# Transformer layer with gated recurrence, convolution and product-key experts

A Trainium2 kernel in Tile, and a series of changes to it. Each change is traced through the code, then its result is given.

The kernel normalises and modulates 1024 tokens, projects them with matmuls split into high and low parts, runs a 31-tap convolution over all of them and a gated recurrence over 512-token chunks, and then sends tokens to product-key experts by dense passes and by gathered rows. Secondary work is written as generators in `Side` queues, and `tick` advances these at set rates between groups of matmuls. Vector instructions that `side` emits in a `tick` receive an ordering edge to `beats[0]`, an earlier vector instruction of the main stream. Before the dense passes PSUM is shared by the rotating pools `acc` and `hps` and two single banks, while `line()` hands out `gt` tiles from `gat0` and `gat1` in turn. Order comes from tracked reads and writes of tiles and from slots, which a tile receives at its first write in the code order of its tag.

## The inputs

The reference program's inputs, by name, type and shape:

~~~text
x: float32 [1, 1024, 1024]
c: float32 [1, 1024]
ada_w: float32 [1, 1024, 6144]
ada_b: float32 [1, 6144]
norm1_g: float32 [1, 1024]
w_in: float32 [1, 1024, 8192]
lb_logits: float32 [2, 1024]
hg_norm_g: float32 [1, 1024]
w_a: float32 [1, 1024, 1024]
conv_w: float32 [1, 31, 1024]
conv_b: float32 [1, 1024]
conv_ln_g: float32 [1, 1024]
conv_ln_b: float32 [1, 1024]
w_b: float32 [1, 1024, 1024]
w_out: float32 [1, 1024, 1024]
norm2_g: float32 [1, 1024]
peer_wq: float32 [1, 1024, 2048]
peer_keys: float32 [1, 8, 2, 128, 128]
peer_u: float32 [1, 16384, 1024]
peer_v: float32 [1, 16384, 1024]
final_g: float32 [1024]
~~~

## The kernel

This version passes the check below. Parts that the changes do not touch are left out, as marked.

~~~python
from collections import deque
from contextlib import ExitStack
import numpy as np
import concourse.bass as bass
from concourse import mybir
F32 = mybir.dt.float32
F32R = mybir.dt.float32r
BF16 = mybir.dt.bfloat16
I32 = mybir.dt.int32
U32 = mybir.dt.uint32
AF = mybir.ActivationFunctionType
OP = mybir.AluOpType
AX = mybir.AxisListType
PSUM = bass.MemoryType.PSUM
P = 128
S = 1024
D = 1024
KB = D // P
EPS = 1e-6
TAPS = 31
HALO = TAPS - 1
HEADS = 8
TOPK = 16
NKEYS = 128
T = 512
NB = T // P
CHUNKS = S // T
PASSES = [([0, 1, 2], 3), ([4, 5, 6], 2)]
WIDE = 3
DENSE = [b for bs, nu in PASSES for b in bs[:nu]]
MIXED = [b for bs, nu in PASSES for b in bs[nu:]]
GATHERED = [3, 7]
IGRP = 8
TG = 16
LAG = 2
AHEAD = 2
RATE_PICK = 0.6
RATE_GATHER = 0.2
HASTE = 1.05
LATER = 300
SOONER = 300
REC_BUFS = 2
NORM_RATE = 0.5
NORM_AT = 1
REC_RATE = 2.5
GL_BUFS = 4
BEATS = 2
GAT_BUFS = 3
GAT_MORE = 3
VRAW = 3
TAP_RATE = 0.9
ADA_RATE = 0.15
ROWS = [TOPK // (a + 1) for a in range(TOPK)]
NCAND = sum(ROWS)
LEVELS = [64, 32, 16, 8, 4, 2]
NEG = -3.0e38
LBMIN = 2.0 ** -63
SEL = 4
def bcast_row(ap, n):
    return bass.AP(tensor=ap.tensor, offset=ap.offset, ap=[[0, P], [1, n]])
class Side:
    def __init__(self):
        self.jobs = []
    def start(self, gen, rate):
        self.jobs.append([gen, rate, 0.0, 0])
        return self.jobs[-1]
    def tick(self, tc=None, later=0):
        if tc:
            tc.cur_priority += later
        for job in list(self.jobs):
            job[2] += job[1]
            while job[2] >= 1:
                job[2] -= 1
                job[3] += 1
                if next(job[0], self) is self:
                    self.jobs.remove(job)
                    break
        if tc:
            tc.cur_priority -= later
    def drain(self, n=None):
        while self.jobs and n != 0:
            for _ in self.jobs.pop(0)[0]:
                pass
            n = n and n - 1
    def until(self, ready):
        while not ready():
            for job in list(self.jobs):
                next(job[0], None)
def layer_kernel(tc, a, out):
    def tile_pool(name, bufs, **kw):
        return tc.tile_pool(name=name, bufs=bufs, reuse_waits="tile", **kw)
    nc = tc.nc
    side, rec, norm = Side(), Side(), Side()
    taps, due = deque(), [0.0]
    def work_taps(n):
        while n and taps:
            f, *args = taps.popleft()
            f(*args)
            n -= 1
    beats, seen = deque(maxlen=BEATS), [0]
    def tick():
        code = nc.cur_bb.bb.instructions
        n = len(code)
        for i in range(n - 1, seen[0] - 1, -1):
            if code[i].engine == mybir.EngineType.DVE:
                beats.append(code[i].name)
                break
        side.tick(tc, LATER)
        if len(beats) == BEATS:
            for ins in code[n:]:
                if ins.engine == mybir.EngineType.DVE:
                    tc.add_manual_dep(ins, beats[0], mybir.DependencyInfo(
                        mybir.DependencyClass.NoSync, mybir.DependencyReason.DATA), reason="pace")
        rec.tick(tc, -SOONER)
        norm.tick(tc, -SOONER)
        due[0] = min(due[0] + TAP_RATE, 2.0)
        work_taps(int(due[0]))
        due[0] -= int(due[0])
        seen[0] = len(code)
    ctx = ExitStack()
    with ctx:
        def pool(name, bufs, space=None, right=False):
            kw = {"space": space} if space else {}
            if right:
                kw["side"] = "right"
            return ctx.enter_context(tile_pool(name=name, bufs=bufs, **kw))
        const = pool("const", 1)
        dram = pool("dram", 1, bass.MemoryType.DRAM)
        small = pool("small", 2)
        ctx_gps = ctx.enter_context(ExitStack())
        spare = [ctx_gps.enter_context(tile_pool(name="gps", bufs=1, space=PSUM, side="right"))]
        turn = [0, 0]
        def bank():
            turn[0] += 1
            return spare[turn[0] % len(spare)].tile([P, 4, P], F32, name="gps")
        def cload(name, shape, dt=F32, where=const):
            t = where.tile(shape, dt, name=name)
            nc.sync.dma_start(t, a[name])
            return t
# ... lines 140 to 145 left out
        lmask = const.tile([P, len(LEVELS) + 1, 64], mybir.dt.int8, name="lmask8")
        with tile_pool(name="mask", bufs=1) as mp:
            nc.vector.tensor_copy(lmask, cload("lmask", [P, len(LEVELS) + 1, 64], I32, mp))
        meanw = const.tile([P, P], F32, name="meanw")
        nc.vector.memset(meanw, 1.0 / D)
        state = const.tile([P, HEADS, P], F32, name="state")
        nc.vector.memset(state, 0.0)
        def rstd_of(ssq, n, scale, tag):
            m = small.tile([P, n], F32, name=tag + "m")
            nc.vector.tensor_scalar(m, ssq, scale, EPS, op0=OP.mult, op1=OP.add)
            t = small.tile([P, n], F32, name=tag + "t")
            r = small.tile([P, n], F32, name=tag + "r")
# ... lines 158 to 166 left out
        lb = const.tile([P, KB], F32, name="lb")
        lbc = const.tile([P, KB], F32, name="lbc")
        lmx = small.tile([P, KB], F32, name="lmx")
        le = small.tile([P, 2, KB], F32, name="le")
# ... lines 171 to 179 left out
        rows = dram.tile([8, D], F32, name="rows")
        SH1, A1, G1, SH2, A2, G2 = range(6)
        def ada(js, cols=None):
            with tile_pool(name="ada", bufs=2, side="right") as ap_:
                cT = cload("cT", [P, KB], where=ap_)
                cs = ap_.tile([P, KB], F32, name="cs", bufs=1)
                nc.scalar.activation(cs, cT, AF.Sigmoid)
                nc.vector.tensor_mul(cs, cs, cT)
                csb = ap_.tile([P, KB, P], F32, name="csb", bufs=1)
                nc.vector.tensor_copy(csb, cs[:, :, None].to_broadcast([P, KB, P]))
                for j in js:
                    v, hf = divmod(j, 2)
                    hs = slice(512 * hf, 512 * hf + 512)
                    b = ap_.tile([P, 512], F32, name="adab")
                    nc.sync.dma_start(b, bcast_row(a["ada_b"][512 * j:512 * j + 512], 512))
                    if v in (A1, A2):
                        g = ap_.tile([P, 512], F32, name="adag")
                        nc.sync.dma_start(g, bcast_row(a["norm1_g" if v == A1 else "norm2_g"][hs], 512))
                    ps = bank().rearrange("p x i -> p (x i)")
                    for kh in range(2):
                        w = ap_.tile([P, 4, 512], F32, name="adaw", bufs=3 if cols else 2)
                        nc.sync.dma_start(w, a["ada_w"][j][:, 4 * kh:4 * kh + 4])
                        for k in range(4):
                            nc.tensor.matmul(ps, csb[:, 4 * kh + k], w[:, k], start=kh + k == 0, stop=kh + k == 4)
                        yield
                    r = ap_.tile([P, 512], F32, name="adar")
                    nc.vector.tensor_add(r, ps, b)
                    if v in (A1, A2):
                        nc.vector.scalar_tensor_tensor(r, r, 1.0, g, op0=OP.add, op1=OP.mult)
                    if cols:
                        ps = bank()
                        for x in range(4):
                            nc.tensor.transpose(ps[:, x], r[:, P * x:P * x + P], ident)
                        nc.vector.tensor_copy(cols[v][:, 4 * hf:4 * hf + 4], ps[:, :, 0])
                    else:
                        nc.sync.dma_start(rows[v:v + 1, hs], r[0:1])
        def row(where, i, name, bufs=1):
            t = where.tile([P, D], F32, name=name, bufs=bufs)
            nc.sync.dma_start(t, bcast_row(rows[i], D))
            return t
        def split(hi, lo, src):
            nc.scalar.activation(hi, src, AF.Copy)
            nc.vector.tensor_sub(lo, src, hi.bitcast(F32))
        def transpose_split(pp, src, hi, lo, b):
            for k0 in range(0, KB, 4):
                ps = pp.tile([P, 4, P], F32, name="hps")
                for k in range(4):
                    nc.tensor.transpose(ps[:, k], src[:, P * (k0 + k):P * (k0 + k + 1)], ident)
                d = (slice(None), slice(k0, k0 + 4), slice(P * b, P * b + P))
                split(hi[d], lo[d], ps)
        h1d = dram.tile([S, D], F32, name="h1d")
        u2d = dram.tile([S, D], F32, name="u2d")
        mbd = dram.tile([P, KB, S], F32, name="mbd")
        sgd = dram.tile([P, KB, S], F32, name="sgd")
        cvd = dram.tile([P, KB, S], F32, name="cvd")
        ogd = dram.tile([P, KB, S], F32, name="ogd")
        u2s = dram.tile([len(PASSES), 2, P, KB, P * WIDE], F32, name="u2s")
        wd = dram.tile([S // TG, P, NKEYS, TG], F32, name="wd")
        GQ, GF, GI, GG, GCA, GCB, GGA, GGB = range(8)
        class Mm:
            def __init__(self, mc, plan):
                self.wp = mc.enter_context(tile_pool(name="wp", bufs=4))
                self.acc = mc.enter_context(tile_pool(name="acc", bufs=3, space=PSUM))
                self.hps = mc.enter_context(tile_pool(name="hps", bufs=3, space=PSUM))
                spare.append(mc.enter_context(tile_pool(name="gpx", bufs=1, space=PSUM)))
                mc.callback(spare.pop)
                self.plan = deque(plan)
                self.ready = deque()
                self.ahead = False
            def prepare(self):
                if self.plan:
# ... lines 251 to 253 left out
                    for k in range(2):
                        raw = self.wp.tile([P, 4, 256], F32, name="raw", bufs=2)
                        nc.sync.dma_start(raw, a[name][i][:, 4 * k:4 * k + 4])
                        hi = self.wp.tile([P, 4, 256], F32R, name="whi")
                        lo = self.wp.tile([P, 4, 256], F32R, name="wlo")
                        split(hi, lo, raw)
                        r.append((hi, lo))
                    self.ready.append((name, i, r))
                    tc.cur_priority += SOONER
            def weights(self, name, i):
# ... lines 264 to 269 left out
            def mm3(self, ps, l, r, step):
                for k in range(KB):
# ... lines 272 to 274 left out
                    if k % step == step - 1:
                        tick()
                if self.ahead:
                    self.ahead = False
                    self.prepare()
            def feat(self, w, m, act):
                s = slice(P * m, P * m + P)
                ps = self.acc.tile([P, T], F32, name="acc")
                self.mm3(ps, lambda i, k: w[k // 4][i][:, k % 4, s],
                         lambda i, k: act[i][k] if isinstance(act[i], list) else act[i][:, k], 2)
                return ps
            def tok(self, ws, bs, act):
                ps = self.acc.tile([P, 2, 256], F32, name="acc")
                for x, (w, b) in enumerate(zip(ws, bs)):
                    s = slice(P * b, P * b + P)
                    self.mm3(ps[:, x], lambda i, k: act[i][:, k, s], lambda i, k: w[k // 4][i][:, k % 4], 4)
                return ps
        def normed(M, where, raw):
            for b in range(S // P):
                xt = where.tile([P, D], F32, name="xt", bufs=2)
                nc.sync.dma_start(xt, a["x"][P * b:P * b + P])
                xn = where.tile([P, D], F32, name="xn", bufs=2)
                ssq = small.tile([P, 1], F32, name="ssq")
# ... lines 298 to 300 left out
                for k0 in range(0, KB, 4):
                    ps = M.hps.tile([P, 4, P], F32, name="hps")
# ... lines 303 to 305 left out
        def modulate(raw, u, cols):
            for c in range(CHUNKS):
                for k in range(KB):
                    t = raw[:, k, T * c:T * c + T]
                    nc.vector.tensor_scalar(t, t, cols[A1][:, k:k + 1], cols[SH1][:, k:k + 1],
                                            op0=OP.mult, op1=OP.add)
                    split(u[c][0][:, k], u[c][1][:, k], t)
        def gate(M, where, u, sec, g, dst):
            wg = M.weights("w_in", 4 * sec + g)
            sg = where.tile([P, 2, S], F32, name="sgo")
            for m in range(2):
                for c in range(CHUNKS):
                    nc.scalar.activation(sg[:, m, T * c:T * c + T], M.feat(wg, m, u[c]), AF.Sigmoid)
            nc.sync.dma_start(dst[:, 2 * g:2 * g + 2], sg)
        def conv_in(M, cp, u, g):
            wb = M.weights("w_in", 4 * GCB + g)
            sg = cp.tile([P, 2, S], F32, name="sg")
            for m in range(2):
                for c in range(CHUNKS):
                    nc.scalar.activation(sg[:, m, T * c:T * c + T], M.feat(wb, m, u[c]), AF.Sigmoid)
            wa = M.weights("w_in", 4 * GCA + g)
            for m in range(2):
                while len(taps) > TAPS * (GL_BUFS - 1):
                    work_taps(1)
                gl = cp.tile([P, HALO + S], F32, name="gl", bufs=GL_BUFS)
                nc.gpsimd.memset(gl[:, :HALO], 0.0)
                for c in range(CHUNKS):
                    ts = slice(T * c, T * c + T)
                    nc.vector.tensor_mul(gl[:, HALO + T * c:HALO + T * c + T], M.feat(wa, m, u[c]), sg[:, m, ts])
                ys = []
                for j in range(TAPS):
                    taps.append((tap, cp, gl, ys, 2 * g + m, j))
        def tap(cp, gl, ys, cb, j):
            if j == 0:
                ys.append(cp.tile([P, S], F32, name="y", bufs=2))
# ... lines 341 to 347 left out
        def conv_norm(M, cp, c, ch):
            cv = []
            for k in range(KB):
                cv.append(cp.tile([P, T], F32, name="cv", bufs=KB + 1))
                nc.sync.dma_start(cv[k], cvd[:, k, T * c:T * c + T])
            ch += [], []
            yield
            ps = M.hps.tile([P, T], F32, name="hps")
            for k in range(KB):
                nc.tensor.matmul(ps, meanw, cv[k], start=k == 0, stop=k == KB - 1)
            mean = cp.tile([P, T], F32, name="mean")
            nc.scalar.activation(mean, ps, AF.Copy)
            yield
            ps = M.hps.tile([P, T], F32, name="hps")
            for k in range(KB):
                nc.vector.tensor_sub(cv[k], cv[k], mean)
                sq = cp.tile([P, T], F32, name="sq", bufs=2)
                nc.scalar.activation(sq, cv[k], AF.Square)
                nc.tensor.matmul(ps, meanw, sq, start=k == 0, stop=k == KB - 1)
                yield
            vv = cp.tile([P, T], F32, name="sq", bufs=2)
            nc.vector.tensor_scalar(vv, ps, EPS, None, op0=OP.add)
            rs = mean
            nc.scalar.activation(rs, vv, AF.Ln)
            nc.scalar.activation(rs, rs, AF.Exp, scale=-0.5)
            yield
            nc.vector.tensor_mul(vv, vv, rs)
            nc.vector.tensor_mul(vv, vv, rs)
            nc.vector.tensor_scalar(vv, vv, -0.5, 1.5, op0=OP.mult, op1=OP.add)
            nc.vector.tensor_mul(rs, rs, vv)
            for k in range(KB):
                y = cv[k]
                nc.vector.scalar_tensor_tensor(y, y, vecs[:, 1, k:k + 1], rs, op0=OP.mult, op1=OP.mult)
                sq = cp.tile([P, T], F32, name="sq", bufs=2)
                nc.scalar.activation(sq, y, AF.Sigmoid, bias=vecs[:, 2, k:k + 1])
                nc.vector.scalar_tensor_tensor(y, y, vecs[:, 2, k:k + 1], sq, op0=OP.add, op1=OP.mult)
                ch[0].append(cp.tile([P, T], F32R, name=f"chi{k}"))
                ch[1].append(cp.tile([P, T], F32R, name="cv", bufs=KB + 1))
                split(ch[0][k], ch[1][k], y)
                yield
        def conv_out(M, cp, c, ch):
            for g in range(4):
                wy = M.weights("w_b", g)
                for m in range(2):
                    d = mbd[:, 2 * g + m, T * c:T * c + T]
                    sg = cp.tile([P, T], F32, name="sgb")
                    nc.sync.dma_start(sg, d)
                    nc.vector.tensor_mul(sg, M.feat(wy, m, ch), sg)
                    nc.sync.dma_start(d, sg)
        def merge(M, where, c, mg):
            ts = slice(T * c, T * c + T)
            with tile_pool(name="mgt", bufs=2) as mt:
                og = ([mt.tile([P, T], F32R, name=f"oghi{k}", bufs=1) for k in range(KB)], [])
                raw = [mt.tile([P, T], F32, name="oglo", bufs=KB + 1) for _ in range(KB)]
                for k in range(KB):
                    nc.sync.dma_start(raw[k], ogd[:, k, ts])
                for k in range(KB):
                    og[1].append(mt.tile([P, T], F32R, name="oglo", bufs=KB + 1))
                    split(og[0][k], og[1][k], raw[k])
                for g in range(4):
                    wy = M.weights("w_a", g)
                    for m in range(2):
                        k = 2 * g + m
                        sg = mt.tile([P, T], F32, name="sg2")
                        nc.sync.dma_start(sg, sgd[:, k, ts])
                        mb = mt.tile([P, T], F32, name="mb")
                        nc.sync.dma_start(mb, mbd[:, k, ts])
                        nc.vector.tensor_mul(sg, M.feat(wy, m, og), sg)
                        nc.vector.tensor_add(sg, sg, mb)
                        split(mg[0][:, k], mg[1][:, k], sg)
        def out_norm(M, c, mg, u2):
            with tile_pool(name="on", bufs=2) as mt:
                grow, arow, shrow = (row(mt, v, f"row{v}") for v in (G1, A2, SH2))
                h = mt.tile([P, NB, D], F32, name="h", bufs=1)
                ssq = [small.tile([P, 2], F32, name=f"ssq{b}") for b in range(NB)]
                last = None
                def turn(b, un):
                    transpose_split(M.hps, un, u2[0], u2[1], b)
                    gb = NB * c + b
                    for n, (blocks, nu) in enumerate(PASSES):
# ... lines 428 to 432 left out
                for p in range(2):
                    ws = [M.weights("w_out", 2 * p), M.weights("w_out", 2 * p + 1)]
                    cs = slice(512 * p, 512 * p + 512)
                    for b in range(NB):
                        r = slice(T * c + P * b, T * c + P * b + P)
                        xt = mt.tile([P, 512], F32, name="xr")
# ... lines 439 to 456 left out
        def project(M, hp, g, u):
            q = hp.tile([P, 2, T], F32, name="q", bufs=2)
            w = M.weights("w_in", 4 * GQ + g)
            for m in range(2):
                nc.scalar.activation(q[:, m], M.feat(w, m, u), AF.Copy)
            f = hp.tile([P, 2, T], F32, name="f", bufs=2)
            w = M.weights("w_in", 4 * GF + g)
            for m in range(2):
                nc.scalar.activation(f[:, m], M.feat(w, m, u), AF.Sigmoid)
                h = 2 * g + m
                nc.vector.tensor_scalar(f[:, m], f[:, m], lbc[:, h:h + 1], lb[:, h:h + 1], op0=OP.mult, op1=OP.add)
            v = hp.tile([P, NB, 256], F32, name="v", bufs=2)
            w = M.weights("w_in", 4 * GI + g)
            for b in range(0, NB, 2):
                nc.scalar.activation(v[:, b:b + 2], M.tok((w, w), (b, b + 1), u), AF.Copy)
            zg = hp.tile([P, NB, 256], F32, name="zg", bufs=2)
            w = M.weights("w_in", 4 * GG + g)
            for b in range(0, NB, 2):
                ps = M.tok((w, w), (b, b + 1), u)
                nc.scalar.activation(zg[:, b:b + 2], ps, AF.Sigmoid)
                nc.vector.tensor_mul(zg[:, b:b + 2], ps, zg[:, b:b + 2])
            return q, f, v, zg
        def recurs(M, hp, c, u, between):
            scanm = hp.tile([P, P], F32, name="scanm")
            nc.vector.memset(scanm, 1.0)
            for g in range(4):
                z = project(M, hp, g, u)
                rec.drain()
                rec.start(recur(M, hp, g, c, z, scanm), REC_RATE)
                between(g)
        def recur(M, hp, g, c, z, scanm):
            q, f, v, zg = z
            shape = [P, 2, T]
            bc = hp.tile(shape, F32, name="bc")
            e = hp.tile(shape, F32, name="e", bufs=REC_BUFS)
            k = hp.tile(shape, F32, name="k")
# ... lines 493 to 499 left out
            sc = hp.tile([P, 2, NB, P], F32, name="sc")
            def ch(t, m, b):
                return t[:, m, P * b:P * b + P]
            for m in range(2):
                ps = M.hps.tile([P, NB, P], F32, name="hps")
                for b in range(NB):
                    nc.tensor.matmul(ps[:, b], ch(k, m, b), ch(q, m, b), start=True, stop=True)
                yield
                nc.vector.tensor_mul(sc[:, m], ps, ident[:, None, :].to_broadcast([P, NB, P]))
            for li, h in reversed(list(enumerate(LEVELS + [1]))):
                e = hp.tile(shape, F32, name="e", bufs=REC_BUFS)
                qk = hp.tile(shape, F32, name="qk", bufs=REC_BUFS)
# ... lines 512 to 529 left out
                ps = M.hps.tile([P, 2, NB, 64], F32, name="hps")
                second = qk.rearrange("p m (b g x) -> p m b g x", g=64 // h, x=2 * h)
                for m in range(2):
                    for b in range(NB):
                        nc.tensor.matmul(ps[:, m, b].rearrange("p (g x) -> p g x", x=h), ch(qk, m, b),
                                         second[:, m, b, :, h:], start=True, stop=True)
                    yield
# ... lines 537 to 542 left out
            e = hp.tile(shape, F32, name="e", bufs=REC_BUFS)
            qk = hp.tile(shape, F32, name="qk", bufs=REC_BUFS)
# ... lines 545 to 548 left out
            el = small.tile([P, 2, NB], F32, name="el")
# ... lines 550 to 556 left out
            for m in range(2):
                ps = M.hps.tile([P, NB, P], F32, name="hps")
                for b in range(NB):
                    nc.tensor.transpose(ps[:, b], ch(e, m, b), ident)
                nc.scalar.activation(kt[:, m], ps, AF.Copy)
            o = q.rearrange("p m t -> p (m t)").rearrange("p (b c) -> p b c", c=256)
            for m in range(2):
                h = 2 * g + m
                ps = M.hps.tile([P, NB, P], F32, name="hps")
                for b in range(NB):
                    vb = v[:, b, P * m:P * m + P]
                    nc.tensor.matmul(ps[:, b], sc[:, m, b], vb, start=True, stop=False)
                    nc.tensor.matmul(ps[:, b], ch(qk, m, b), state[:, h], start=False, stop=True)
                    pu = M.hps.tile([P, P], F32, name="hps")
                    nc.tensor.matmul(pu, kt[:, m, b], vb, start=True, stop=True)
# ... lines 572 to 576 left out
            hrow = hp.tile([P, 256], F32, name="hrow")
# ... lines 578 to 580 left out
            ssq = small.tile([P, 2 * NB], F32, name="hssq")
# ... lines 582 to 587 left out
            for _ in range(6):
                yield
            yield from recur_end(M, hp, g, o, c)
        def recur_end(M, hp, g, o, c):
            for m in range(2):
                ps = M.hps.tile([P, NB, P], F32, name="hps")
                for b in range(NB):
                    nc.tensor.transpose(ps[:, b], o[:, b, P * m:P * m + P], ident)
                yield
                og = hp.tile([P, T], F32, name="og")
                nc.scalar.activation(og, ps.rearrange("p b t -> p (b t)"), AF.Copy)
                nc.sync.dma_start(ogd[:, 2 * g + m, T * c:T * c + T], og)
        def topk(vals, idx, src, work):
            nc.vector.max(vals[:, 0:8], src)
            nc.vector.max_index(idx[:, 0:8], vals[:, 0:8], src)
            nc.vector.match_replace(work, vals[:, 0:8], src, NEG)
            nc.vector.max(vals[:, 8:16], work)
            nc.vector.max_index(idx[:, 8:16], vals[:, 8:16], work)
        def ask(M, c, u2):
            with tile_pool(name="ask", bufs=2, side="right") as rt:
                keys = rt.tile([P, 2 * HEADS, NKEYS], F32, name="keys", bufs=1)
                nc.sync.dma_start(keys, a["keysT"])
                sv = [peer.tile([P, 2 * HEADS, TOPK], F32, name=f"sv{b}") for b in range(NB)]
                si = [peer.tile([P, 2 * HEADS, TOPK], mybir.dt.uint16, name=f"si{b}") for b in range(NB)]
                for h in range(HEADS):
                    w = M.weights("wq", h)
                    for m in range(2):
                        l = 2 * h + m
                        qt = rt.tile([P, T], F32, name="qt")
                        nc.scalar.activation(qt, M.feat(w, m, u2), AF.Copy)
                        ps = M.hps.tile([P, NB, P], F32, name="hps")
                        for b in range(NB):
                            nc.tensor.matmul(ps[:, b], qt[:, P * b:P * b + P], keys[:, l], start=True, stop=True)
                        st = rt.tile([P, NB, P], F32, name="st")
                        nc.scalar.activation(st, ps, AF.Copy)
                        for b in range(NB):
                            wk = rt.tile([P, P], F32, name="wk")
                            topk(sv[b][:, l], si[b][:, l], st[:, b], wk)
                return {NB * c + b: (sv[b], si[b]) for b in range(NB)}
        def own(b):
            return b if b in GATHERED else b % NB
        def select(sp, b, sv, si):
            n = HEADS * TOPK
            tab = sp.tile([P, 2, TOPK, SEL * TOPK], BF16, name="tab")
            for x in range(2):
                nc.scalar.activation(tab[:, x], tri[:, x, :, None].to_broadcast([P, TOPK, SEL * TOPK]), AF.Copy)
            fi = sp.tile([P, 2 * HEADS, TOPK], BF16, name="fi")
            nc.vector.tensor_copy(fi, si)
            s4 = sv.rearrange("p (h x) k -> p h x k", x=2)
            cand = sp.tile([P, HEADS, NCAND], F32, name="cand")
# ... lines 638 to 647 left out
            ts = sp.tile([P, HEADS, TOPK], F32, name="ts")
            pos = sp.tile([P, HEADS, TOPK], U32, name="pos")
            for h in range(HEADS):
                wk = sp.tile([P, NCAND], F32, name="wk2", bufs=2)
                topk(ts[:, h], pos[:, h], cand[:, h], wk)
                yield
            tx = sp.tile([P, HEADS, TOPK], F32, name="tx")
            nc.vector.tensor_sub(tx, ts, ts[:, :, 0:1].to_broadcast([P, HEADS, TOPK]))
            nc.scalar.activation(ts, tx, AF.Exp)
            pf = sp.tile([P, n], BF16, name="pf")
            nc.vector.tensor_copy(pf, pos.rearrange("p h k -> p (h k)"))
            yield
            ij = peer.tile([P, 2, n], F32, name=f"ij{own(b)}")
            m = SEL * TOPK
            f4 = fi.rearrange("p (h x) k -> p x k h", x=2)
            def rows(v):
                return v[:, None, :].to_broadcast([P, TOPK, m])
            def lookup(dst, one, x, hs):
                ix = sp.tile([P, TOPK, SEL, TOPK], BF16, name="ix")
                nc.scalar.activation(ix, f4[:, x, :, hs, None].to_broadcast([P, TOPK, SEL, TOPK]), AF.Copy)
                ix = ix.rearrange("p a h k -> p a (h k)")
                nc.vector.tensor_mul(ix, one, ix)
                total(dst, ix)
            def total(dst, v):
                for w in (8, 4, 2):
                    nc.vector.tensor_add(v[:, :w], v[:, :w], v[:, w:2 * w])
                nc.vector.tensor_add(dst, v[:, 0], v[:, 1])
            for x in range(HEADS // SEL):
                hs = slice(SEL * x, SEL * x + SEL)
                cs = slice(m * x, m * x + m)
                ge = sp.tile([P, TOPK + 1, m], BF16, name="ge")
                nc.vector.memset(ge[:, TOPK], 0.0)
                nc.vector.tensor_tensor(ge[:, :TOPK], rows(pf[:, cs]), tab[:, 0], op=OP.is_ge)
                one = sp.tile([P, TOPK, m], BF16, name="one")
# ... lines 682 to 684 left out
                col = sp.tile([P, m], BF16, name="col")
# ... lines 686 to 693 left out
            sm = small.tile([P, HEADS], F32, name="sm")
            nc.vector.tensor_reduce(sm, ts, axis=AX.X, op=OP.add)
            nc.vector.reciprocal(sm, sm)
            gate = peer.tile([P, HEADS, TOPK], F32, name=f"gate{own(b)}")
# ... lines 698 to 700 left out
        def numbers(ij):
            n = HEADS * TOPK
            ei = gats[0].tile([P, n], I32, name="ei", bufs=2)
            ef = gats[0].tile([P, n], F32, name="ef", bufs=1)
# ... lines 705 to 707 left out
        def line():
            turn[1] += 1
            return gats[turn[1] % len(gats)].tile([P, D], F32, name="gt")
        def gathered(table, ei, j):
            gt = line()
            nc.gpsimd.indirect_dma_start(out=gt, out_offset=None, in_=a[table],
                                         in_offset=bass.IndirectOffsetOnAxis(ap=ei[:, j:j + 1], axis=0))
            return gt
        def gather_u(b):
# ... lines 717 to 721 left out
            ut = gats[0].tile([P, D], F32, name="ut", bufs=1)
            nc.sync.dma_start(ut, u2d[P * b:P * b + P])
            act = gats[0].tile([P, n], F32, name="act", bufs=1)
# ... lines 725 to 732 left out
        def gather_v(b):
            y = gats[0].tile([P, D], F32, name="yg", bufs=1)
# ... lines 735 to 744 left out
            nc.vector.tensor_mul(y, y, fin["grow"])
            yield from finish(b, y)
        def spread(sp, b, ij, w):
            ps = bank()
            for x, src in enumerate((ij[:, 0], ij[:, 1], w)):
                nc.tensor.transpose(ps[:, x], src, ident)
            tr = sp.tile([P, 3, P], F32, name="tr")
# ... lines 752 to 754 left out
            for n in range(P // 4 + 2):
                if out_:
                    ps, c = out_
                    if c % TG == 0:
                        wt = sp.tile([P, NKEYS, TG], F32, name="wt")
# ... lines 760 to 769 left out
                if n < P // 4:
                    oj = sp.tile([P, 4, P], F32, name="oj", bufs=2)
                    oi = sp.tile([P, 4, P], F32, name="oi", bufs=2)
# ... lines 773 to 781 left out
            done.add(b)
        done, weighed, picked, number, fin, gats = set(), set(), {}, {}, {}, []
        def pick(res):
            sp = ctx.enter_context(tile_pool(name="spr", bufs=1, side="right"))
            for c in range(CHUNKS):
                blocks = range(NB * c, NB * c + NB)
                for b in sorted(blocks, key=lambda b: (b not in MIXED, b not in GATHERED or c, b)):
                    while b not in res:
                        yield
                    with tile_pool(name="sel", bufs=1, side="right") as sl:
                        picked[b] = yield from select(sl, b, *res[b])
                gats.append(ctx.enter_context(tile_pool(
                    name=f"gat{c}", bufs=GAT_MORE if c else GAT_BUFS, side="right")))
                for b in sorted(blocks, key=lambda b: (b in MIXED, b)):
                    if b not in GATHERED:
                        while b in MIXED and b not in weighed:
                            yield
                        yield from spread(sp, b, *picked[b])
        def gather():
            first, later = GATHERED[0], GATHERED[1:]
            yield from gather_u(first)
            v = gather_v(first)
            for _ in v:
# ... lines 805 to 807 left out
            for b in MIXED:
                yield from gather_u(b)
            yield from v
            for b in later:
                yield from gather_u(b)
                yield from gather_v(b)
        def dense(fc):
            n = P * WIDE
            lag = AHEAD + LAG
            end = len(PASSES) * NKEYS
            yps = fc.enter_context(tile_pool(name="yps", bufs=1, space=PSUM))
            ups = fc.enter_context(tile_pool(name="ups", bufs=1, space=PSUM))
            dp = fc.enter_context(tile_pool(name="dp", bufs=2))
            up = fc.enter_context(tile_pool(name="up", bufs=2))
            fin["grow"] = row(dp, G2, "g2row")
            fin["fg"] = dp.tile([P, D], F32, name="fg", bufs=1)
            nc.sync.dma_start(fin["fg"], bcast_row(a["final_g"], D))
            raw_u, raw_v, cut_u, cut_v, acts, wg, ws, u2, ys = ({} for _ in range(9))
            def cut(pool, raw, name, shape, bufs=2):
                hi = pool.tile(shape, F32R, name=name + "hi", bufs=bufs)
                lo = pool.tile(shape, F32R, name=name + "lo", bufs=bufs)
                split(hi, lo, raw)
                return hi, lo
            def cut_half(s, kh):
                if s < end:
                    cut_u[s, kh] = cut(up, raw_u[s][:, 4 * kh:4 * kh + 4], "u", [P, 4, P], 4)
            def tokens(p):
                m = P * PASSES[p][1]
                for kh in range(2):
                    u2[kh] = up.tile([P, 2, 4, n], F32R, name=f"u2{kh}", bufs=1)
                    for x in range(2):
                        nc.sync.dma_start(u2[kh][:, x, :, :m].bitcast(F32), u2s[p, x, :, 4 * kh:4 * kh + 4, :m])
            def dots(s):
                m = P * PASSES[s // NKEYS][1]
                ps = ups.tile([P, n], F32, name="ups")
                for kh in range(2):
                    hi, lo = cut_u.pop((s, kh))
                    for k in range(4):
# ... lines 846 to 849 left out
                        if k == 1:
                            tick()
                    cut_half(s + 2, kh)
                    tick()
                acts[s] = dp.tile([P, n // TG, TG], F32, name="act", bufs=AHEAD + 2)
                nc.scalar.activation(acts[s][:, :m // TG], ps[:, :m].rearrange("p (b t) -> p b t", t=TG), AF.Gelu)
            def weigh(s):
# ... lines 857 to 859 left out
                hi = dp.tile([P, n], F32R, name="whi", bufs=LAG + 1)
                lo = dp.tile([P, n], F32R, name="wlo", bufs=LAG + 1)
                split(hi.rearrange("p (b t) -> p b t", t=TG), lo.rearrange("p (b t) -> p b t", t=TG), w)
                ws[s] = hi, lo
            def add(s):
                p, i = divmod(s, NKEYS)
                whi, wlo = ws.pop(s)
                vhi, vlo = cut_v.pop(s)
                first, last = i == 0, i == NKEYS - 1
                for x, b in enumerate(PASSES[p][0]):
                    r = slice(P * x, P * x + P)
                    if first:
                        ys[x] = [yps.tile([P, 512], F32, name=f"y{x}{dh}") for dh in range(2)]
                    for dh in range(2):
                        c = slice(512 * dh, 512 * dh + 512)
                        nc.tensor.matmul(ys[x][dh], whi[:, r], vhi[:, c], start=first, stop=False)
                        nc.tensor.matmul(ys[x][dh], whi[:, r], vlo[:, c], start=False, stop=False)
                    for dh in range(2):
                        c = slice(512 * dh, 512 * dh + 512)
                        nc.tensor.matmul(ys[x][dh], wlo[:, r], vhi[:, c], start=False, stop=last)
                    if last:
                        y = line()
                        for dh in range(2):
                            c = slice(512 * dh, 512 * dh + 512)
                            nc.vector.tensor_mul(y[:, c], ys[x][dh], fin["grow"][:, c])
                        side.start(finish(b, y), 0.5)
                    else:
                        tick()
            for s in range(-IGRP, end + lag):
                if s == -IGRP:
                    tokens(0)
                j = s - AHEAD + IGRP - 2
                if 0 <= j < end and j % IGRP == 0:
                    blocks = PASSES[j // NKEYS][0]
                    i = j % NKEYS
                    if i == 0:
                        side.until(lambda: done.issuperset(blocks))
                    t0 = P * blocks[0] // TG
                    wg[j // IGRP] = dp.tile([P, n // TG, IGRP, TG], F32, name="wgrp")
# ... lines 899 to 901 left out
                if 0 <= j < end:
                    raw_u[j] = up.tile([P, KB, P], F32, name="uraw", bufs=2)
                    nc.sync.dma_start(raw_u[j], a["peer_uT"][j % NKEYS])
                j = s - lag + 3
                if 0 <= j < end:
                    i = j % NKEYS
                    raw_v[j] = dp.tile([P, D], F32, name="vraw", bufs=VRAW)
# ... lines 909 to 913 left out
                if 0 <= j < end:
                    cut_v[j] = cut(dp, raw_v.pop(j), "v", [P, D])
                if 0 <= s < end:
                    if s and s % NKEYS == 0:
                        tokens(s // NKEYS)
                    dots(s)
# ... lines 920 to 923 left out
        def finish(b, y):
            ht = line()
            nc.sync.dma_start(ht, h1d[P * b:P * b + P])
            yield
            nc.vector.tensor_add(y, y, ht)
            yield
            ssq = small.tile([P, 1], F32, name="fssq")
            nc.scalar.activation(ht, y, AF.Square, accum_out=ssq)
            yield
            r = rstd_of(ssq, 1, 1.0 / D, "rs")
            nc.vector.scalar_tensor_tensor(y, y, r, fin["fg"], op0=OP.mult, op1=OP.mult)
            nc.sync.dma_start(out[P * b:P * b + P], y)
        res = {}
        plan = [("w_in", 4 * sec + g) for g in range(4) for sec in (GCB, GCA, GGB, GGA)]
        plan += [("w_in", 4 * sec + g) for g in range(4) for sec in (GQ, GF, GI, GG)]
        def whole(name, n=4):
            return [(name, g) for g in range(n)]
# ... lines 941 to 943 left out
        with ExitStack() as mc:
            M = Mm(mc, plan)
            u1p, u0c = mc.enter_context(ExitStack()), ExitStack()
            pools = (u0c.enter_context(tile_pool(name="u0p", bufs=1, side="right")),
                     u1p.enter_context(tile_pool(name="u1p", bufs=1)))
            def tiles(where, names):
                return [where.tile([P, KB, T], F32R, name=n) for n in names]
            u = [tiles(p, ("uhi", "ulo")) for p in pools]
            with tile_pool(name="un", bufs=1) as un:
                raw = un.tile([P, KB, S], F32, name="rawx")
                normed(M, un, raw)
                cols = {v: un.tile([P, KB], F32, name=f"col{v}") for v in (SH1, A1)}
                for _ in ada((2, 3, 0, 1), cols):
                    pass
                side.start(ada((4, 5, 6, 7, 8, 9, 10, 11)), ADA_RATE)
                modulate(raw, u, cols)
            with tile_pool(name="cv", bufs=1) as cp:
                for g in range(4):
                    conv_in(M, cp, u, g)
                    gate(M, cp, u, GGB, g, mbd)
                    gate(M, cp, u, GGA, g, sgd)
                work_taps(len(taps))
            side.drain()
            def rest(c):
                with tile_pool(name="u2p", bufs=1) as up:
                    u2 = tiles(up, ("u2hi", "u2lo"))
                    with tile_pool(name="mgp", bufs=1) as gp:
                        mg = tiles(gp, ("mhi", "mlo"))
                        merge(M, gp, c, mg)
                        out_norm(M, c, mg, u2)
                    if c:
                        side.until(lambda: len(picked) == NB)
                    res.update(ask(M, c, u2))
            u1d = dram.tile([2, P, KB, T], F32, name="u1d")
            for x in range(2):
                nc.sync.dma_start(u1d[x], u[1][x].bitcast(F32))
            u1p.close()
            with tile_pool(name="hg", bufs=1) as hp:
                ch = []
                cp = u0c.enter_context(tile_pool(name="cn", bufs=1, side="right"))
                recurs(M, hp, 0, u[0], lambda g: g == NORM_AT and norm.start(
                    conv_norm(M, cp, 0, ch), NORM_RATE))
                norm.drain()
                conv_out(M, cp, 0, ch)
                u0c.close()
                rec.drain()
            peer = pool("peer", 1, right=True)
            rest(0)
            picks = side.start(pick(res), RATE_PICK)
            gathers = side.start(gather(), RATE_GATHER)
            with tile_pool(name="hg", bufs=1) as hp:
                with tile_pool(name="u1q", bufs=1) as up:
                    u1 = tiles(up, ("u1hi", "u1lo"))
                    for x in range(2):
                        nc.sync.dma_start(u1[x].bitcast(F32), u1d[x])
                    recurs(M, hp, 1, u1, lambda g: None)
                with tile_pool(name="cn", bufs=1) as cp:
                    ch = []
                    for _ in conv_norm(M, cp, 1, ch):
                        tick()
                    conv_out(M, cp, 1, ch)
                    rec.drain()
            rest(1)
        with ExitStack() as fc:
            steps, blocks = HEADS * TOPK, [b for bs, nu in PASSES for b in bs]
            total = S // P * (1 + HEADS + 1 + 3 * HEADS // SEL + 1) + len(blocks) * (P // 4 + 2)
            picks[1] = (total - picks[3]) / (7 * (NKEYS - 6)) * HASTE
            total = steps * (len(MIXED) + 2 * len(GATHERED))
            gathers[1] = (total - gathers[3]) / (7 * (len(PASSES) * NKEYS - 8)) * HASTE
            dense(fc)
            side.drain()
def prepare(i):
    f = np.float32
# ... lines 1017 to 1033 left out
    d["ident"] = np.eye(P, dtype=f)
    m = np.zeros((P, len(LEVELS) + 1, 64), np.int32)
    for li, h in enumerate(LEVELS + [1]):
        for c in range(64):
# ... lines 1038 to 1041 left out
    d["tri"] = np.tile(np.stack([starts, np.arange(TOPK)]).astype(f), (P, 1, 1))
    d["iota"] = np.tile(np.arange(P, dtype=f), (P, 1))
    return {k: np.ascontiguousarray(v) for k, v in d.items()}
def kernel(**inputs):
    import concourse.bacc as _bacc
    import concourse.tile as _tile
    from concourse.bass_utils import run_bass_kernel_spmd as _run
    arrays = prepare({k: np.asarray(v) for k, v in inputs.items()})
    nc = _bacc.Bacc("TRN2", target_bir_lowering=False, num_devices=1)
    args = {}
    for name, v in arrays.items():
        args[name] = nc.dram_tensor(f"in_{name}_dram", v.shape, mybir.dt.from_np(v.dtype), kind="ExternalInput").ap()
    out = nc.dram_tensor("out_0_dram", (S, D), F32, kind="ExternalOutput").ap()
    with _tile.TileContext(nc, schedule_with_timeline_sim=True) as tc:
        layer_kernel(tc, args, out)
    r = _run(nc, [{f"in_{k}_dram": v for k, v in arrays.items()}], core_ids=[0])
    return r.results[0]["out_0_dram"].reshape(1, S, D)
~~~

## The check

Each version is built for the chip and then run in the instruction-level simulator with its race detector on. The run must end, and the outputs must be finite and agree with the reference within bounds. A version can fail by a data race (a PSUM bank conflict among them), a semaphore race, a deadlock, NaN or inf, wrong values, a read of memory that it has not written, or a refusal by the build. The simulator fills memory that was never written with NaN and refuses most reads of bytes that still belong to an earlier tile. Tile gives a tile its slot at its first write; tiles of one tag take their slots in the order in which the code first writes them, while other ready work may be reordered; a deadlock over slots is found when the kernel is built.

## Change 1, to the kernel above

~~~diff
--- before.py
+++ after.py
@@ -42,10 +42,12 @@
 REC_BUFS = 2
 NORM_RATE = 0.5
 NORM_AT = 1
-REC_RATE = 2.5
+END_WAIT = 12
+ACC = 2
+REC_RATE = 1.4
 GL_BUFS = 4
 BEATS = 2
-GAT_BUFS = 3
+GAT_BUFS = 2
 GAT_MORE = 3
 VRAW = 3
 TAP_RATE = 0.9
@@ -90,7 +92,7 @@
     def tile_pool(name, bufs, **kw):
         return tc.tile_pool(name=name, bufs=bufs, reuse_waits="tile", **kw)
     nc = tc.nc
-    side, rec, norm = Side(), Side(), Side()
+    side, rec, norm, tail = Side(), Side(), Side(), Side()
     taps, due = deque(), [0.0]
     def work_taps(n):
         while n and taps:
@@ -113,6 +115,7 @@
                         mybir.DependencyClass.NoSync, mybir.DependencyReason.DATA), reason="pace")
         rec.tick(tc, -SOONER)
         norm.tick(tc, -SOONER)
+        tail.tick()
         due[0] = min(due[0] + TAP_RATE, 2.0)
         work_taps(int(due[0]))
         due[0] -= int(due[0])
@@ -239,8 +242,8 @@
         class Mm:
             def __init__(self, mc, plan):
                 self.wp = mc.enter_context(tile_pool(name="wp", bufs=4))
-                self.acc = mc.enter_context(tile_pool(name="acc", bufs=3, space=PSUM))
-                self.hps = mc.enter_context(tile_pool(name="hps", bufs=3, space=PSUM))
+                self.acc = mc.enter_context(tile_pool(name="acc", bufs=ACC, space=PSUM))
+                self.hps = mc.enter_context(tile_pool(name="hps", bufs=6 - ACC, space=PSUM))
                 spare.append(mc.enter_context(tile_pool(name="gpx", bufs=1, space=PSUM)))
                 mc.callback(spare.pop)
                 self.plan = deque(plan)
@@ -481,6 +484,7 @@
             nc.vector.memset(scanm, 1.0)
             for g in range(4):
                 z = project(M, hp, g, u)
+                tail.drain()
                 rec.drain()
                 rec.start(recur(M, hp, g, c, z, scanm), REC_RATE)
                 between(g)
@@ -559,7 +563,8 @@
                 for b in range(NB):
                     nc.tensor.transpose(ps[:, b], ch(e, m, b), ident)
                 nc.scalar.activation(kt[:, m], ps, AF.Copy)
-            o = q.rearrange("p m t -> p (m t)").rearrange("p (b c) -> p b c", c=256)
+            tail.drain()
+            o = hp.tile([P, NB, 256], F32, name="o")
             for m in range(2):
                 h = 2 * g + m
                 ps = M.hps.tile([P, NB, P], F32, name="hps")
@@ -585,10 +590,10 @@
             o4 = o.rearrange("p b (m c) -> p (b m) c", c=P)
             nc.vector.tensor_mul(o4, o4, r[:, :, None].to_broadcast([P, 2 * NB, P]))
             nc.vector.tensor_mul(o, o, zg)
-            for _ in range(6):
-                yield
-            yield from recur_end(M, hp, g, o, c)
+            tail.start(recur_end(M, hp, g, o, c), 1)
         def recur_end(M, hp, g, o, c):
+            for _ in range(END_WAIT):
+                yield
             for m in range(2):
                 ps = M.hps.tile([P, NB, P], F32, name="hps")
                 for b in range(NB):
@@ -819,6 +824,7 @@
             ups = fc.enter_context(tile_pool(name="ups", bufs=1, space=PSUM))
             dp = fc.enter_context(tile_pool(name="dp", bufs=2))
             up = fc.enter_context(tile_pool(name="up", bufs=2))
+            fin["pool"] = dp
             fin["grow"] = row(dp, G2, "g2row")
             fin["fg"] = dp.tile([P, D], F32, name="fg", bufs=1)
             nc.sync.dma_start(fin["fg"], bcast_row(a["final_g"], D))
@@ -878,7 +884,7 @@
                         c = slice(512 * dh, 512 * dh + 512)
                         nc.tensor.matmul(ys[x][dh], wlo[:, r], vhi[:, c], start=False, stop=last)
                     if last:
-                        y = line()
+                        y = fin["pool"].tile([P, D], F32, name="yf", bufs=2)
                         for dh in range(2):
                             c = slice(512 * dh, 512 * dh + 512)
                             nc.vector.tensor_mul(y[:, c], ys[x][dh], fin["grow"][:, c])
@@ -922,7 +928,7 @@
                 if s - lag >= 0:
                     add(s - lag)
         def finish(b, y):
-            ht = line()
+            ht = fin["pool"].tile([P, D], F32, name="hf", bufs=1)
             nc.sync.dma_start(ht, h1d[P * b:P * b + P])
             yield
             nc.vector.tensor_add(y, y, ht)
@@ -957,12 +963,12 @@
                     pass
                 side.start(ada((4, 5, 6, 7, 8, 9, 10, 11)), ADA_RATE)
                 modulate(raw, u, cols)
-            with tile_pool(name="cv", bufs=1) as cp:
-                for g in range(4):
-                    conv_in(M, cp, u, g)
-                    gate(M, cp, u, GGB, g, mbd)
-                    gate(M, cp, u, GGA, g, sgd)
-                work_taps(len(taps))
+            cvc = ExitStack()
+            cp = cvc.enter_context(tile_pool(name="cv", bufs=1, side="right"))
+            for g in range(4):
+                conv_in(M, cp, u, g)
+                gate(M, cp, u, GGB, g, mbd)
+                gate(M, cp, u, GGA, g, sgd)
             side.drain()
             def rest(c):
                 with tile_pool(name="u2p", bufs=1) as up:
@@ -980,13 +986,19 @@
             u1p.close()
             with tile_pool(name="hg", bufs=1) as hp:
                 ch = []
-                cp = u0c.enter_context(tile_pool(name="cn", bufs=1, side="right"))
-                recurs(M, hp, 0, u[0], lambda g: g == NORM_AT and norm.start(
-                    conv_norm(M, cp, 0, ch), NORM_RATE))
+                def between(g):
+                    if g == NORM_AT:
+                        work_taps(len(taps))
+                        cvc.close()
+                        ch.append(u0c.enter_context(tile_pool(name="cn", bufs=1, side="right")))
+                        ch.append([])
+                        norm.start(conv_norm(M, *ch[:1], 0, ch[1]), NORM_RATE)
+                recurs(M, hp, 0, u[0], between)
                 norm.drain()
-                conv_out(M, cp, 0, ch)
+                conv_out(M, ch[0], 0, ch[1])
                 u0c.close()
                 rec.drain()
+                tail.drain()
             peer = pool("peer", 1, right=True)
             rest(0)
             picks = side.start(pick(res), RATE_PICK)
@@ -1003,6 +1015,7 @@
                         tick()
                     conv_out(M, cp, 1, ch)
                     rec.drain()
+                    tail.drain()
             rest(1)
         with ExitStack() as fc:
             steps, blocks = HEADS * TOPK, [b for bs, nu in PASSES for b in bs]
~~~

The change moves `recur_end` into a `tail` job, gives `o` its own tile, carries the `cv` pool into `recurs`, splits PSUM by `ACC`, and puts the `finish` tiles in `fin["pool"]`. Two things are to be checked: whether all queued `taps` are emitted before `cvc.close()` and before `conv_norm` reads `cvd`, and whether the third `yf` can get one of two slots without blocking the `finish` that frees it.

`conv_in` queues 31 entries per `gl`, and `while len(taps) > TAPS * (GL_BUFS - 1)` leaves at most 93 + 31 = 124 after the last group. `recurs` calls `between(g)` for all four groups. At g = 1 it runs `work_taps(len(taps))`, then `cvc.close()`, then opens "cn" and starts `conv_norm`. The deque is therefore empty before the pool closes, and each load from `cvd` is emitted after every tap. "ada" is closed by the end of `side.drain()`, so "cv" is on top of the right-hand stack.

The last `add` of a pass emits three `y` without a `tick()`. The third `yf` waits for the first `finish`, which comes first for `hf` and `fssq`. At rate 0.5 its four steps fall on ticks 2, 4, 6 and 8; the next `dots` gives four ticks and the next `add` three. That `add` emits no vector instruction, so at tick 8 `beats[0]` predates it, and in the code up to there only that `add` needs the third block's PSUM tiles emptied. After the second pass `side.drain()` adds no pacing edge. The first `yf` is freed and the third follows.

Verdict: it passes the check.

Result: the version passed the check.

## Change 2, on top of change 1

~~~diff
--- before.py
+++ after.py
@@ -42,9 +42,9 @@
 REC_BUFS = 2
 NORM_RATE = 0.5
 NORM_AT = 1
-END_WAIT = 12
+END_WAIT = 20
 ACC = 2
-REC_RATE = 1.4
+REC_RATE = 2.5
 GL_BUFS = 4
 BEATS = 2
 GAT_BUFS = 2
@@ -928,7 +928,7 @@
                 if s - lag >= 0:
                     add(s - lag)
         def finish(b, y):
-            ht = fin["pool"].tile([P, D], F32, name="hf", bufs=1)
+            ht = line()
             nc.sync.dma_start(ht, h1d[P * b:P * b + P])
             yield
             nc.vector.tensor_add(y, y, ht)
~~~

The change raises `END_WAIT` and `REC_RATE` and takes `ht` in `finish` from `line()`, while `y` stays in `yf`. Two things are to be checked: whether each `ht` can get a `gt` slot without waiting on work that itself waits for that `finish`, and whether `tail` has emitted every read of `o` before the next `recur` writes its `o`.

The three dense `finish` jobs stand side by side in `side.jobs` with rate 0.5, so after the first pass their first steps fall in one tick and make three consecutive `line()` calls; after the second, `side.drain()` runs the three jobs one after another. The first and third `ht` go to one `gat` pool, the second to the other. Each `finish` asks for one `gt` only, and its `y` is a `yf`, so no dense `y` stands in the ring; gathers ahead belong to the gather job. The third `ht` can sit in its slot while the third `yf` waits for the first `finish`, but the first `ht` precedes it in the tag. `Square` frees that `ht`, and the store to `out` frees the first `yf`.

`recur_end` now yields 20 times before its transposes, while `recur` runs at 2.5 steps a tick. In `recur`, `tail.drain()` stands directly before `o = hp.tile([P, NB, 256], F32, name="o")`, and `drain` runs every queued generator to its end. All reads of the previous `o` are thus emitted before the new tile is written, and its single slot is released by them. A last `tail.drain()` runs inside the `hg` pool.

Verdict: it passes the check.

Result: the version passed the check.

## Change 3, on top of change 1

~~~diff
--- before.py
+++ after.py
@@ -44,7 +44,7 @@
 NORM_AT = 1
 END_WAIT = 12
 ACC = 2
-REC_RATE = 1.4
+REC_RATE = 2.5
 GL_BUFS = 4
 BEATS = 2
 GAT_BUFS = 2
@@ -242,8 +242,8 @@
         class Mm:
             def __init__(self, mc, plan):
                 self.wp = mc.enter_context(tile_pool(name="wp", bufs=4))
-                self.acc = mc.enter_context(tile_pool(name="acc", bufs=ACC, space=PSUM))
-                self.hps = mc.enter_context(tile_pool(name="hps", bufs=6 - ACC, space=PSUM))
+                self.acc = mc.enter_context(tile_pool(name="acc", bufs=3, space=PSUM))
+                self.hps = mc.enter_context(tile_pool(name="hps", bufs=3, space=PSUM))
                 spare.append(mc.enter_context(tile_pool(name="gpx", bufs=1, space=PSUM)))
                 mc.callback(spare.pop)
                 self.plan = deque(plan)
@@ -484,7 +484,6 @@
             nc.vector.memset(scanm, 1.0)
             for g in range(4):
                 z = project(M, hp, g, u)
-                tail.drain()
                 rec.drain()
                 rec.start(recur(M, hp, g, c, z, scanm), REC_RATE)
                 between(g)
@@ -563,8 +562,7 @@
                 for b in range(NB):
                     nc.tensor.transpose(ps[:, b], ch(e, m, b), ident)
                 nc.scalar.activation(kt[:, m], ps, AF.Copy)
-            tail.drain()
-            o = hp.tile([P, NB, 256], F32, name="o")
+            o = q.rearrange("p m t -> p (m t)").rearrange("p (b c) -> p b c", c=256)
             for m in range(2):
                 h = 2 * g + m
                 ps = M.hps.tile([P, NB, P], F32, name="hps")
~~~

The change raises `REC_RATE`, sets `acc` and `hps` to three buffers each, makes `o` a view of `q` again, and drops both `tail.drain()` calls in `recurs` and `recur`. Two things are to be checked: whether `project` can write a new `q` while `recur_end` still has to read the `o` in that slot, and whether three `hps` buffers serve `recur`, `conv_norm` and `tail` together.

`q` has `bufs=2`, so group g + 2 reuses the slot of group g, which now also holds `o`. `recur_end` of g is queued no later than `rec.drain()` in iteration g + 1. `project` of g + 2 emits its first `q` write after the four ticks of one `feat`, while the transposes follow 12 yields in `project` of g + 1, so they stand first in the code. The slot is released only after every accessor of the old `q`, its view `o` included, so the write waits. The transposes need the old `o`, `ident` and an `hps` tile, nothing of the new `q`. At one step a tick they are emitted within the 32 ticks of `project` of g + 1.

PSUM holds 3 + 3 banks plus `gps` and `gpx`, which is the eight that the Trainium skill's page "PSUM — Partial Sum Buffer" gives. Of three `hps` slots, `conv_norm` holds one and frees it without asking for another. `recur` holds one `ps` and asks for `pu`: two. A `recur_end` tile is freed by its copy into `og`. `rec.drain()` before `rec.start` keeps one `recur` in progress, so the third slot always returns.

Verdict: it passes the check.

Result: the version passed the check.

## Change 4, on top of change 1

~~~diff
--- before.py
+++ after.py
@@ -41,10 +41,10 @@
 SOONER = 300
 REC_BUFS = 2
 NORM_RATE = 0.5
-NORM_AT = 1
+NORM_AT = 2
 END_WAIT = 12
 ACC = 2
-REC_RATE = 1.4
+REC_RATE = 2.5
 GL_BUFS = 4
 BEATS = 2
 GAT_BUFS = 2
@@ -884,7 +884,7 @@
                         c = slice(512 * dh, 512 * dh + 512)
                         nc.tensor.matmul(ys[x][dh], wlo[:, r], vhi[:, c], start=False, stop=last)
                     if last:
-                        y = fin["pool"].tile([P, D], F32, name="yf", bufs=2)
+                        y = line()
                         for dh in range(2):
                             c = slice(512 * dh, 512 * dh + 512)
                             nc.vector.tensor_mul(y[:, c], ys[x][dh], fin["grow"][:, c])
~~~

The change starts `conv_norm` one group later, raises `REC_RATE`, and takes the dense `y` from `line()` instead of `yf`. Two things are to be checked: whether the `gt` slots held by three `y` tiles are freed without waiting on gathers queued behind them, and whether the `cv` pool and `taps` can stay open until `between(2)` without breaking pool order or `cvd` reads.

`line()` alternates between `gat0` with two slots and `gat1` with three. The last `add` of a pass calls it three times without a `tick()`, so two `y` fall in one pool and one in the other; either pool has slots for its share once the gathers ahead of it are read. Each `y` is freed by the store to `out` in its `finish`. That `finish` takes `ht` from "hf", `ssq` from "fssq" and its scale from the `rs` tiles. None of these is a `gt`, and "hf" passes from block to block as each `Square` ends. Gathers queued behind the `y` tiles wait for `finish`, but `finish` waits for no gather behind it.

`between(2)` runs `work_taps(len(taps))`, `cvc.close()` and `norm.start` in that order, whatever the ticks of three `project` calls have left of at most 124 entries. On the right side "cv" lies above "u0p"; "ada" above it is closed by the end of `side.drain()`, and "hg" lies on the left. "cn" opens only after "cv" closes, and `u0c.close()` removes "cn" before "u0p". `conv_norm` loads `cvd` after all taps are emitted, and `norm.drain()` finishes it after group 3.

Verdict: it passes the check.

Result: the version passed the check.

## Change 5, on top of change 4

~~~diff
--- before.py
+++ after.py
@@ -115,7 +115,6 @@
                         mybir.DependencyClass.NoSync, mybir.DependencyReason.DATA), reason="pace")
         rec.tick(tc, -SOONER)
         norm.tick(tc, -SOONER)
-        tail.tick()
         due[0] = min(due[0] + TAP_RATE, 2.0)
         work_taps(int(due[0]))
         due[0] -= int(due[0])
@@ -884,7 +883,7 @@
                         c = slice(512 * dh, 512 * dh + 512)
                         nc.tensor.matmul(ys[x][dh], wlo[:, r], vhi[:, c], start=False, stop=last)
                     if last:
-                        y = line()
+                        y = fin["pool"].tile([P, D], F32, name="yf", bufs=2)
                         for dh in range(2):
                             c = slice(512 * dh, 512 * dh + 512)
                             nc.vector.tensor_mul(y[:, c], ys[x][dh], fin["grow"][:, c])
~~~

The change removes `tail.tick()` from `tick`, so `tail` advances only in its drains, and returns the dense `y` to `yf` with two buffers. Two things are to be checked: whether the remaining `tail.drain()` calls emit every `recur_end` before `o` is rewritten and `ogd` is read, and whether the third `yf` can wait for a slot without holding up the `finish` that frees it.

`recur_end` of group g enters `tail` as the last act of its `recur`. If that occurs during `project` of g + 1, the `tail.drain()` after `project` emits it. If it occurs in `rec.drain()`, the `tail.drain()` directly before `o = hp.tile(...)` in the next `recur` emits it. Either way the transposes that read the old `o` precede the write of the new one in its single slot. Group 3 is covered by `rec.drain()` and `tail.drain()` at the end of each "hg" block, before `rest` calls `merge`, which loads `ogd`. The `END_WAIT` yields cost nothing in a drain.

The dense `y` is a `yf` with two slots, so the third waits for the first block's store to `out`. That `finish` comes first for "hf" and "fssq". Its steps fall on ticks 2, 4, 6 and 8 after the last `add`. Four ticks lie in the next `dots`, three in the next `add`, which emits matmuls only. At tick 8 `beats[0]` is therefore older than that `add`, the one place that waits for the third block's banks. No pacing edge of that `finish` leads back to the third `yf`; after the second pass `side.drain()` adds none.

Verdict: it passes the check.

Result: the version passed the check.

## Change 6, on top of change 1

~~~diff
--- before.py
+++ after.py
@@ -44,7 +44,7 @@
 NORM_AT = 1
 END_WAIT = 12
 ACC = 2
-REC_RATE = 1.4
+REC_RATE = 2.5
 GL_BUFS = 4
 BEATS = 2
 GAT_BUFS = 2
@@ -563,7 +563,6 @@
                 for b in range(NB):
                     nc.tensor.transpose(ps[:, b], ch(e, m, b), ident)
                 nc.scalar.activation(kt[:, m], ps, AF.Copy)
-            tail.drain()
             o = hp.tile([P, NB, 256], F32, name="o")
             for m in range(2):
                 h = 2 * g + m
~~~

The change raises `REC_RATE` and drops the `tail.drain()` before `o` is allocated in `recur`. Two things are to be checked: whether the next `o`, with one buffer, can wait for an earlier `recur_end` that is emitted after it, and whether `hps` keeps a free slot for that `recur_end` while `recur` holds tiles waiting to be copied to `o`.

`o` is a tile of `hp` with one buffer. If `recur` of group g ends during `project` of g + 1, the `tail.drain()` after `project` emits its `recur_end` before the next `recur` starts. If it ends in `rec.drain()`, `recur_end` first yields 12 times while the next `recur` advances 2.5 steps a tick, so the new `o` can come earlier in the code. A slot is released only after all accessors of its tile, so the new `o` waits for those transposes. They need the finished old `o`, `ident` and an `hps` tile, and nothing of the new `o`.

`hps` has 6 - 2 = 4 slots. While `o` is withheld, `recur` keeps a `ps` for m = 0 and one for m = 1. `conv_norm` keeps one, which its own `cv` and `sq` work frees. That makes three. `pu` serves `state` and passes through the fourth, and after m = 1 this `recur` asks for no more. The fourth slot then serves `recur_end`, whose copy into `og` frees it. The next `recur` starts only after another `tail.drain()`, so no second pair of `ps` piles up.

Verdict: it passes the check.

Result: the version passed the check.

## Change 7, on top of change 6

~~~diff
--- before.py
+++ after.py
@@ -42,7 +42,7 @@
 REC_BUFS = 2
 NORM_RATE = 0.5
 NORM_AT = 1
-END_WAIT = 12
+END_WAIT = 20
 ACC = 2
 REC_RATE = 2.5
 GL_BUFS = 4
@@ -563,7 +563,7 @@
                 for b in range(NB):
                     nc.tensor.transpose(ps[:, b], ch(e, m, b), ident)
                 nc.scalar.activation(kt[:, m], ps, AF.Copy)
-            o = hp.tile([P, NB, 256], F32, name="o")
+            o = q.rearrange("p m t -> p (m t)").rearrange("p (b c) -> p b c", c=256)
             for m in range(2):
                 h = 2 * g + m
                 ps = M.hps.tile([P, NB, P], F32, name="hps")
~~~

The change raises `END_WAIT` to 20 and makes `o` a view of `q` instead of a separate tile. Two things are to be checked: whether the `q` written by a later `project` can wait for `recur_end` reads of `o`, and whether those transposes can obtain `hps` slots while both `acc` buffers wait on that `q`.

`q` has two buffers, so `project` of group g + 2 reuses the slot in which `o` of group g lies. `recur_end` of g is queued no later than `rec.drain()` of iteration g + 1. With 20 yields its first transposes come in the `tail.drain()` after `project` of g + 1, before `project` of g + 2 emits its first `q` write. The release of the old `q` depends on every access, those through `o` included, so the new write waits for those transposes. They are all emitted in that `tail.drain()`, and they read only `o` and `ident`.

The two `feat` results for the new `q` hold both `acc` buffers, and `project` can go no further. The transposes take `hps`, a separate pool of four banks. Ahead of them stand tiles of `recur` for g and at most one in use by `conv_norm`. That `recur` works on `q`, `f`, `v` and `zg` of its own group and writes `o` into a `q` that already has its slot, so it frees its `ps` and `pu` without `acc`. `conv_norm` uses `cv` and `sq`. The transposes get a slot, `og` is filled, and the old `q` is released.

Verdict: it passes the check.

Result: the version passed the check.
